# A change to a kernel

A Trainium2 kernel in Tile for eight cores. Each change is traced through the code before it is run; then its result is given, and at the end why.

## The inputs

From the reference program:

~~~python
D_MODEL = 1024
BATCH = 1
SEQ = 256
DEPTH = 2
CHUNK = 64
EPS = 1e-6
F_MIN = 1e-6
DKA = 128
HA = D_MODEL // DKA
WA = HA * DKA
HB = 8
DKB = D_MODEL // HB
DVB = 2 * DKB
WB_QK = HB * DKB
WB_V = HB * DVB
ROPE_BASE = 10000.0
RET_GN_EPS = 1e-5
NC = 64
HC = D_MODEL // NC
WC = HC * NC
W_LORA = 64
A_LORA = 64
RWKV_GN_EPS = 64e-5
C_SHIFT = 3 * WC + 2 * W_LORA + 2 * A_LORA
IN_SIZES = (WA, WA, WA, WA, WA,
            WB_QK, WB_QK, WB_V, WB_V,
            C_SHIFT, WC,
            3 * D_MODEL)
IN_OFFSETS = tuple(int(v) for v in np.cumsum(IN_SIZES)[:-1])
N_IN = int(sum(IN_SIZES))
kernel_name = "hybrid_hgrn2_retention_rwkv7_bidir"
_first_inputs = setup_float32
_narrow_inputs = setup_float32
~~~

The reference program's inputs, by name, type and shape, before any split over the cores:

~~~text
x: bfloat16 [1, 256, 1024]
norm_g: bfloat16 [2, 1024]
w_in: bfloat16 [2, 1024, 18688]
hgrn_lb_logits: bfloat16 [2, 2, 1024]
hgrn_norm_g: bfloat16 [2, 8, 128]
ret_norm_g: bfloat16 [2, 8, 256]
ret_norm_b: bfloat16 [2, 8, 256]
rwkv_mu: bfloat16 [2, 2, 3328]
rwkv_w0: bfloat16 [2, 2, 1024]
rwkv_w_lora_b: bfloat16 [2, 2, 64, 1024]
rwkv_a0: bfloat16 [2, 2, 1024]
rwkv_a_lora_b: bfloat16 [2, 2, 64, 1024]
rwkv_k_k: bfloat16 [2, 1024]
rwkv_k_a: bfloat16 [2, 1024]
rwkv_r_k: bfloat16 [2, 1024]
rwkv_ln_g: bfloat16 [2, 16, 64]
rwkv_ln_b: bfloat16 [2, 16, 64]
w_branch_a: bfloat16 [2, 1024, 1024]
w_branch_b: bfloat16 [2, 2048, 1024]
w_branch_c: bfloat16 [2, 1024, 1024]
w_out: bfloat16 [2, 1024, 1024]
final_norm_g: bfloat16 [1024]
~~~

## The kernel

This version passes the check below. Parts that the changes do not touch are left out, as marked.

~~~python
import numpy as np
from concourse import mybir
import concourse.bass as bass
A = mybir.AluOpType
F = mybir.ActivationFunctionType
BF = mybir.dt.bfloat16
F32 = mybir.dt.float32
U16 = mybir.dt.uint16
D = 1024
T = 256
OFF_A = 0
OFF_B = 5120
# ... lines 13 to 16 left out
GRP = [list(range(8))]
# ... lines 18 to 39 left out
    for li, hs in enumerate((16, 8)):
# ... lines 41 to 58 left out
def kernel(tc, ins, outs):
    nc = tc.nc
    V_, S_, G_, PE_ = nc.vector, nc.scalar, nc.gpsimd, nc.tensor
# ... lines 62 to 65 left out
    with es:
        cp = es.enter_context(tc.sbuf_pool(name="cp", bufs=1))
# ... lines 68 to 73 left out
        def sb(shape, dt=BF, tag=None, pool=None):
            uid[0] += 1
            return (pool or sp).tile(list(shape), dt, name=f"{tag}_{uid[0]}", tag=tag)
# ... lines 77 to 79 left out
        def ps(shape, dt=F32):
            return _ps(pc_, "pc", shape, dt)
        def psa(shape, dt=F32):
            return _ps(pa_, "pa", shape, dt)
        def psj(shape, dt=F32):
            return _ps(pj, "pj", shape, dt)
# ... lines 86 to 106 left out
        x_tok = sb([128, 2, 1024], BF, "T2")
# ... lines 108 to 112 left out
                        t=sb([128, 8, 384], BF, "wt", wp), b=sb([128, 8, 512], BF, "wb", wp),
# ... lines 114 to 156 left out
        W = [weight_tiles(), None]
        wl0 = weight_loads(0, W[0])
        def const(name, dt, shape, eng=None):
# ... lines 160 to 166 left out
        def vload(name, src, n, k=1):
# ... lines 168 to 173 left out
        ident = const("ident", BF, [128, 128])
# ... lines 175 to 195 left out
        bones = const("bones", BF, [128, 128])
# ... lines 197 to 202 left out
        for nm in ("rwkv_ln_g", "rwkv_ln_b", "hgrn_norm_g"):
# ... lines 204 to 207 left out
        vload("ngo", ins["norm_g"][:, own], 2)
# ... lines 209 to 215 left out
        dret = sb([128, 512], BF, "k_dret", cp)
        nc.sync.dma_start(out=dret[:], in_=dtab[ds(pid * 128, 128), :])
        next(wl0)
        fgb = sb([128, 128], BF, "fgb", cp)
        nc.gpsimd.dma_start(out=fgb[:], in_=ins["final_norm_g"][own].partition_broadcast(128))
        x_mine = sb([128, 2, 128], BF, "x_mine", cp)
        nc.sync.dma_start(out=x_mine[:], in_=xr[:, :, own])
        for _ in wl0:
            pass
        ones = sb([128, 128], BF, "ones", cp)
        V_.memset(ones[:], 1.0)
        onesf = sb([128, 256], F32, "onesf", cp)
        V_.memset(onesf[:], 1.0)
        epst = {}
        for i, e in enumerate((1e-6, 1e-5, 64e-5, 1e-12, 1.0)):
            t = sb([128, 1], F32, f"eps{i}", cp)
            V_.memset(t[:], e)
            epst[e] = t
        Pt = sb([128, 5, 258], BF, "Pt", cp)
        V_.memset(Pt[:], 0.0)
        pfc = sb([128, 2, 258], F32, "pfc", cp)
        V_.memset(pfc[:], 0.0)
        pfa = sb([128, 2, 258], F32, "pfa", cp)
        G_.memset(pfa[:], 0.0)
        NT0_ = sb([128, 2, 4, 64], BF, "NTZ", cp)
        G_.memset(NT0_[:], 0.0)
        SK = [sb([128, 2, 4, 64], BF, f"SK{k}", cp) for k in range(3)]
        for k in range(3):
            G_.memset(SK[k][:], 0.0)
        smk = sb([128, 6, 2, 32], BF, "smk", cp)
        G_.memset(smk[:], 0.0)
        N0 = sb([128, 2, 4, 64], BF, "NZ", cp)
# ... lines 248 to 256 stand in the diff
            t = sb(src.shape, F32, tag)
            act(t[:], src, F.Ln, bias=epst[eps][:], scale=scale)
            act(dst, t[:], F.Exp, scale=-0.5)
        wz = sb([128, 256], BF, "wz", cp)
        V_.memset(wz[:], 0.0)
        def warm(n, rhs):
            t = ps([128, 256])
            for _ in range(n):
                PE_.matmul(t[:], lhsT=wz[:, 0:128], rhs=rhs, start=True, stop=True)
        warm(15, wz[:])
        ss0 = sb([128, 2], F32, "ss0")
        scr = sb([128, 1024], BF, "T3")
        scr2 = sb([128, 1024], BF, "T1")
        act(scr[:], x_tok[:, 0, :], F.Square, accum_out=ss0[:, 0:1])
        V_.scalar_tensor_tensor(scr2[:], x_tok[:, 1, :], 1.0, x_tok[:, 1, :], A.mult, A.mult, accum_out=ss0[:, 1:2])
        rs0 = sb([128, 2], F32, "rs0")
        rsqrt(rs0[:], ss0[:], 1.0 / D, 1e-6)
        table("sigmoid_and_others")
        dgr = sb([128, 2, 128], BF, "dgr")
        for b in range(2):
            V_.tensor_scalar(dgr[:, b, :], ident[:], rs0[:, b:b + 1], None, A.mult)
        vec = sb([128, 20, 16], F32, "vec", cp)
        def vprep(s0, s1, n):
            vps = psa([128, s1 - s0, n], BF)
            for s in range(s0, s1):
                PE_.transpose(vps[:, s - s0, :], rows[0:n, s, :], ident[0:n, 0:n])
            V_.tensor_copy(vec[:, s0:s1, 0:n], vps[:])
        def vc(name, off=0):
            i = vidx[name]
            return vec[:, i, off:off + 1]
        vprep(0, 1, 16)
        hT = sb([128, 8, 256], BF, "hT")
        for kk in range(8):
            tp = ps([128, 256])
            for b in range(2):
                PE_.matmul(tp[:, b * 128:(b + 1) * 128], lhsT=x_tok[:, b, kk * 128:(kk + 1) * 128], rhs=dgr[:, b, :], start=True, stop=True)
            if kk % 2:
                V_.tensor_scalar(hT[:, kk, :], tp[:], vc("ng", kk), None, A.mult)
            else:
                S_.activation(hT[:, kk, :], tp[:], F.Copy, scale=vc("ng", kk))
        vprep(1, 6, 4)
        vprep(6, 8, 4)
        muc = sb([128, 5, 2], F32, "muc", cp)
        mv = vec[:, 1:6, 0:4].rearrange("p i (l d) -> p i l d", l=2)
        V_.tensor_add(muc[:].unsqueeze(3), mv[:, :, :, 0:1], mv[:, :, :, 1:2])
        V_.tensor_scalar(muc[:], muc[:], -1.0, 1.0, A.mult, A.add)
        na0 = sb([128, 4], F32, "na0", cp)
        V_.tensor_scalar(na0[:], vec[:, vidx["rwkv_a0"], 0:4], -1.0, None, A.mult)
        dg = [sb([128, 5, 3, 128], BF, f"dg{l}", cp) for l in range(2)]
        def make_dg(l, eng):
            for i in (3, 4, 1, 0, 2):
                eng.tensor_scalar(dg[l][:, i, 0, :], ident[:], muc[:, i, l:l + 1], None, A.mult)
                eng.tensor_scalar(dg[l][:, i, 1, :], ident[:], vc(f"mu{i}", 2 * l), None, A.mult)
                eng.tensor_scalar(dg[l][:, i, 2, :], ident[:], vc(f"mu{i}", 2 * l + 1), None, A.mult)
        make_dg(0, V_)
        make_dg(1, G_)
        HP = [slice(0, 64), slice(64, 128)]
        rest = {}
        def late_consts():
# ... lines 316 to 318 left out
            lbv = sb([128, 2, 2], F32, "lbv", cp)
            oml = sb([128, 2, 2], F32, "oml", cp)
            noml = sb([128, 2, 2], F32, "noml", cp)
            fml = sb([128, 2, 2], F32, "fml", cp)
            V_.memset(lbv[:], 0.0)
            lbd = sb([128, 2], F32, "lbd", cp)
            V_.tensor_sub(lbd[:], vec[:, lbl, 2:4], vec[:, lbl, 0:2])
            act(lbv[:, 1, :], lbd[:], F.Sigmoid)
            V_.tensor_scalar(oml[:], lbv[:], -1.0, 1.0, A.mult, A.add)
            V_.tensor_scalar(noml[:], lbv[:], 1.0, -1.0, A.mult, A.add)
            V_.tensor_scalar(fml[:], lbv[:], -1.0, 1e-6, A.mult, A.add)
            nka = sb([128, 2], F32, "nka", cp)
            V_.tensor_scalar(nka[:], vec[:, vidx["rwkv_k_a"], 0:2], -1.0, None, A.mult)
            idb = sb([128, 64], BF, "idb", cp)
            for h in range(2):
                V_.tensor_copy(idb[HP[h], :], ident[HP[h], HP[h]])
            swp = sb([128, 128], BF, "swp", cp)
            V_.tensor_copy(swp[:, 0:64], ident[:, 64:128])
            V_.tensor_copy(swp[:, 64:128], ident[:, 0:64])
            rest.update(lbv=lbv, oml=oml, noml=noml, fml=fml, nka=nka, swp=swp, idb=idb)
# ... lines 339 to 349 stand in the diff
            w = W[l]
# ... lines 351 to 359 stand in the diff
                    yield 131
            def shift(dst, i):
                PE_.matmul(dst, lhsT=dg[l][:, i, 0, :], rhs=Pt[:, i, 1:257], start=True, stop=False)
                PE_.matmul(dst, lhsT=dg[l][:, i, 1, :], rhs=Pt[:, i, 0:256], start=False, stop=False)
                PE_.matmul(dst, lhsT=dg[l][:, i, 2, :], rhs=Pt[:, i, 2:258], start=False, stop=True)
            def gate_part(k, sp_, i0):
                n = len(sp_)
                b = psj([128, n, 256])
                for j, (g, c0) in enumerate(sp_):
                    yield from projg(b[:, j, :], w[g], c0)
                gx = sb([128, n, 256], BF, f"gx{k % 2}")
# ... lines 371 to 374 left out
                gt = sb([128, n, 256], BF, f"gate{k}")
# ... lines 376 to 378 left out
                for j in range(n):
                    gate[i0 + j] = gt[:, j, :]
            def a_level(s, cv_, QK, X):
# ... lines 382 to 385 left out
                ref = cv[:, :, :, 0, s - 1:s].to_broadcast([128, 2, nb, s])
                G_.tensor_tensor(dv[:, :, :, 0, :], ref, cv[:, :, :, 0, :], A.subtract)
                G_.tensor_tensor(dv[:, :, :, 1, :], cv[:, :, :, 1, :], ref, A.subtract)
# ... lines 389 to 397 left out
                X[s] = xt
            def upto(g, n):
                for _ in range(n):
                    c_ = next(g, None)
                    if c_ is None:
                        return
                    yield c_
            def background():
                oml, noml, fml, lbv = (rest[k] for k in ("oml", "noml", "fml", "lbv"))
                b1 = psj([128, 2, 256])
                yield from projg(b1[:, 0, :], w["a"], 128)
                yield from projg(b1[:, 1, :], w["a"], 256)
# ... lines 410 to 415 left out
                V_.tensor_scalar(xa[:, 0:2, :], b1[:], -40.0, None, A.max)
                sig(slice(0, 2))
                b2 = psj([128, 256])
# ... lines 419 to 431 left out
                X = {}
# ... lines 433 to 514 left out
                mb = psj([128, 2, 256])
                for e in range(2):
                    PE_.matmul(mb[:, 0, :], lhsT=ones[:], rhs=obs[:, e, :], start=e == 0, stop=e == 1)
                    yield 131
                cb = sb([128, 2, 256], BF, "cenb")
                for e in range(2):
                    V_.scalar_tensor_tensor(cb[:, e, :], mb[:, 0, :], -1.0 / 256, obs[:, e, :], A.mult, A.add)
                sqb = sb([128, 2, 256], BF, "sqb")
                S_.activation(sqb[:], cb[:], F.Square)
                GB = sb([128, 2, 256], BF, "GB")
                HB = sb([128, 2, 256], BF, "HB")
                for e in range(2):
                    V_.tensor_scalar(GB[:, e, :], gate[1 + e], vc(f"ret_norm_g{e}", l), None, A.mult)
                    V_.tensor_scalar(HB[:, e, :], gate[1 + e], vc(f"ret_norm_b{e}", l), None, A.mult)
                V_.tensor_tensor(GB[:], cb[:], GB[:], A.mult)
                GA = sb([128, 256], BF, "GA")
                V_.tensor_scalar(GA[:], gate[0], vc("hgrn_norm_g", l), None, A.mult)
                ST = psa([128, 2, 256])
                x128 = X[128]
# ... lines 534 to 536 left out
                for s in (64, 32):
                    for n in range(128 // s):
                        o = 2 * s * n
                        b, po = o // 128, o % 128
                        lo, hi = slice(o, o + s), slice(o + s, o + 2 * s)
                        PE_.matmul(ST[po:po + s, b, hi], lhsT=X[s][:, 0, lo], rhs=X[s][:, 0, hi], start=True, stop=True, tile_position=(0, po))
                        PE_.matmul(ST[po + s:po + 2 * s, b, lo], lhsT=X[s][:, 1, hi], rhs=X[s][:, 1, lo], start=True, stop=True, tile_position=(0, po + s))
                    yield 220
                yield from upto(g2, 4)
                for g in range(8):
                    q, b = g % 4, g // 4
                    qs = slice(32 * q, 32 * q + 32)
                    PE_.matmul(ST[qs, b, 32 * g:32 * g + 32], lhsT=ident[qs, qs], rhs=dsum[qs, b, :], start=True, stop=True, tile_position=(32 * q, 32 * q))
                yield 220
                stb = sb([128, 2, 256], BF, "stb")
                S_.activation(stb[:], ST[:], F.Copy)
                yield from upto(g2, 4)
                for e in range(2):
                    PE_.matmul(mb[:, 1, :], lhsT=ones[:], rhs=sqb[:, e, :], start=e == 0, stop=e == 1)
                yield 262
                rsb = sb([128, 256], BF, "rsb")
                rsqrt(rsb[:], mb[:, 1, :], 1.0 / 256, 1e-5, "rsqb")
                yb = sb([128, 2, 256], BF, "yb")
                V_.tensor_tensor(yb[:], GB[:], rsb[:].unsqueeze(1).to_broadcast([128, 2, 256]), A.mult)
                ybo = sb([128, 2, 256], BF, "ybo")
                V_.tensor_tensor(ybo[:], yb[:], HB[:], A.add)
                R["send"]("b", ybo[:].rearrange("p a t -> p (a t)"))
                oa = psa([128, 256])
                for jb in range(2):
                    PE_.matmul(oa[:], lhsT=tok[:, jb, 0:128], rhs=stb[:, jb, :], start=jb == 0, stop=jb == 1)
                yield 262
                sqa = sb([128, 256], BF, "sqa")
                S_.activation(sqa[:], oa[:], F.Square)
                oag = sb([128, 256], BF, "oag")
                V_.tensor_tensor(oag[:], oa[:], GA[:], A.mult)
                yield from upto(g2, 6)
                msa = psa([128, 256])
# ... lines 574 to 585 stand in the diff
            def fg(on):
                if on:
                    hp[0] = tc.high_priority(offset=4000)
                    hp[0].__enter__()
                else:
                    hp[0].__exit__(None, None, None)
                    hp[0] = None
            def bg(ns):
                fg(False)
                debt[0] += ns
                while debt[0] > 0:
                    c_ = next(BG, None)
                    if c_ is None:
                        debt[0] = 0
                        break
                    debt[0] -= c_
                fg(True)
# ... lines 603 to 639 stand in the diff
                bm = sb([128, 2, 2], F32, "bm")
                for d in range(2):
                    V_.tensor_tensor_scan(pfc[:, d, 1:257], onesf[:], sw[:, d, :], 0.0, A.mult, A.add)
                V_.tensor_scalar(bm[:, 0, :], pfc[:, :, 128:129].rearrange("p d o -> p (d o)"), KAP, None, A.mult)
                V_.tensor_scalar(bm[:, 1, :], pfc[:, :, 128:129].rearrange("p d o -> p (d o)"), -KAP, None, A.mult)
                if l == 0:
                    late_consts()
                s10 = ps([128, 2, 256])
                shift(s10[:, 1, :], 1)
                LA = ps([128, 2, 256])
                for d in range(2):
# ... lines 651 to 653 left out
                kkr = sb([128, 256], BF, "kkr")
                V_.tensor_scalar(kkr[:], s10[:, 1, :], vc("rwkv_k_k", l), None, A.mult)
                sqk = sb([128, 256], BF, "sqk")
                S_.activation(sqk[:], s10[:, 1, :], F.Square, scale=vc("rwkv_k_k", l))
                kbf = sb([128, 256], BF, "kbf")
                S_.activation(kbf[:], s10[:, 1, :], F.Copy)
                table("natural_log_exp_and_others")
                proj(b1[:, 0, :], w["c"], 0)
                V_.tensor_copy(Pt[:, 0, 1:257], b1[:, 0, :])
                ssk = ps([128, 256])
                PE_.matmul(ssk[:], lhsT=bones[:], rhs=sqk[:], start=True, stop=True)
                inv = sb([128, 256], BF, "invk")
                rsqrt(inv[:], ssk[:], 1.0, 1e-12, "rsqk")
# ... lines 667 to 669 left out
                b2 = psj([128, 256])
                proj(b2[:], w["c"], 256)
                V_.tensor_copy(Pt[:, 2, 1:257], b2[:])
                shift(s10[:, 0, :], 0)
                rbf = sb([128, 256], BF, "rbf")
                S_.activation(rbf[:], s10[:, 0, :], F.Copy)
                BKD = sb([128, 2, 2, 256], BF, "BKD")
                an = sb([128, 2, 256], BF, "an")
                V_.tensor_scalar(an[:], ca[:], -1.0, None, A.add)
                tk = sb([128, 2, 256], BF, "tk")
                V_.tensor_scalar(tk[:], ca[:], rest["nka"][:, l:l + 1], 1.0, A.mult, A.add)
                kk_ = sb([128, 256], BF, "kk_")
                V_.tensor_tensor(kk_[:], kkr[:], inv[:], A.mult)
# ... lines 683 to 687 left out
                V_.tensor_tensor(BKD[:, :, 0, :], an[:], kk_[:].unsqueeze(1).to_broadcast([128, 2, 256]), A.mult)
                for d in range(2):
                    V_.tensor_tensor(XBK[:, d, 0], BKD[:, d, 0], EK[d], A.mult)
                    V_.tensor_tensor(XZR[:, d, 0, :], EZ[d], kk_[:], A.mult)
                bg(4200)
                nps = ps([128, 2, 4, 64])
                tps = ps([128, 2, 4, 64])
# ... lines 695 to 709 left out
                vfm = sb([128, 256], BF, "vfm")
# ... lines 711 to 722 left out
                for j in range(6):
# ... lines 724 to 726 left out
                    for d in range(2):
                        if j < 5:
                            if j != 4:
                                p1 = ps([128, 4, 64])
                            p2 = ps([128, 4, 2, 64])
                            for c in range(4):
                                for h in range(2):
                                    if j == 0:
                                        mmh(p2[HP[h], c, 0, :], N[HP[h], d, c, :], NT0_[HP[h], d, c, :], h)
                                    elif j == 4:
                                        mmh(p2[HP[h], c, 1, :], N[HP[h], d, c, :], NP[HP[h], d, c, 1, :], h)
                                    else:
                                        mmh(p2[HP[h], c], N[HP[h], d, c, :], NP[HP[h], d, c].rearrange("p a t -> p (a t)"), h)
                            for c in range(4):
                                for h in range(2):
                                    nt = NT0_[HP[h], d, c, :] if j == 0 else NP[HP[h], d, c, 0, :]
                                    mmh(p2[HP[h], c, 0, :] if j == 4 else p1[HP[h], c, :], nt, N[HP[h], d, c, :], h)
                            if j < 4:
                                S_.activation(NPn[:, d, :, 0, :], p2[:, :, 0, :], F.Copy)
                            if j == 4:
                                S_.activation(Nn[:, d], p2[:, :, 0, :], F.Copy)
                            elif d == 0:
                                V_.tensor_copy(Nn[:, d], p1[:])
                            else:
                                S_.activation(Nn[:, d], p1[:], F.Copy)
                            if j == 0:
                                V_.tensor_tensor(NPn[:, d, :, 1, :], NT0_[:, d], idb[:].unsqueeze(1).to_broadcast([128, 4, 64]), A.add)
                            else:
                                V_.tensor_tensor(NPn[:, d, :, 1, :], p2[:, :, 1, :], NP[:, d, :, 1, :], A.add)
                        else:
                            p2 = ps([128, 4, 64])
                            for c in range(4):
                                for h in range(2):
                                    mmh(p2[HP[h], c, :], N[HP[h], d, c, :], NP[HP[h], d, c, 1, :], h)
                            V_.tensor_tensor(NPn[:, d, :, 1, :], p2[:], NP[:, d, :, 1, :], A.add)
                        if d == 0:
                            if j in (1, 2, 3):
                                zr_scores(j - 1)
                                pass
                        else:
                            if j == 2:
                                vt = ps([128, 4, 64])
                                for c in range(4):
                                    for h in range(2):
                                        mmh(vt[HP[h], c, :], vfm[HP[h], ck(c)], cenm[HP[h], HP[h]], h)
                                vtk = sb([128, 4, 64], BF, "vtk")
                                S_.activation(vtk[:], vt[:], F.Copy)
                            if j == 4:
                                xt_ps = ps([128, 2, 2, 3, 64], BF)
                                for dd in range(2):
                                    for m in range(2):
                                        for s in range(3):
                                            c = s if dd == 0 else 3 - s
                                            for h in range(2):
                                                PE_.transpose(xt_ps[HP[h], dd, m, s, :], XBK[HP[h], dd, m, ck(c)], ident[HP[h], HP[h]], tile_position=(64 * h, 64 * h))
                                XT = sb([128, 2, 2, 3, 64], BF, "XT")
                                for dd in range(2):
                                    S_.activation(XT[:, dd], xt_ps[:, dd], F.Copy)
                            bg(1900)
                    N, NP = Nn, NPn
                    if j == 1:
                        ks = sb([128, 256], BF, "ksum")
# ... lines 789 to 795 stand in the diff
                def cc_(s, d):
# ... lines 797 to 803 stand in the diff
                    if sf_ > 0:
                        t.append((Ss[sf_ - 1], (0,), None, 0))
                    if sb_ > 0:
                        t.append((Ss[sb_ - 1], (1,), None, 1))
                    if c == 0:
                        t[3], t[-1] = t[-1], t[3]
                    if c == 3:
                        t[2], t[-1] = t[-1], t[2]
                    return t
                def o_mm(c, k0, k1):
                    ts = o_terms(c)
                    for k in range(k0, min(k1, len(ts))):
# ... lines 816 to 826 stand in the diff
                        for h in range(2):
                            mmh(B[HP[h], 0, d, :], KZ[HP[h], d, c, :], vtk[HP[h], c, :], h, True, s == 0)
                            if s > 0:
# ... lines 830 to 840 stand in the diff
                    V_.tensor_copy(U[:, s], B[:, 1])
                    if s < 3:
                        bg(450)
                        for d in range(2):
                            for h in range(2):
                                mmh(B[HP[h], 2, d, :], XT[HP[h], d, 1, s, :], vtk[HP[h], cc_(s, d), :], h, True, False)
                                mmh(B[HP[h], 2, d, :], XT[HP[h], d, 0, s, :], U[HP[h], s, d, :], h, False, True)
                        Ss[s] = sb([128, 2, 64], BF, f"Sb{s}")
                        if s == 0:
# ... lines 850 to 1012 stand in the diff
~~~

## The check

Each version is built for the chip and then run in the instruction-level simulator with its race detector on. The run must end, and the outputs must be finite and agree with the reference within bounds. A version can fail by a data race, a semaphore race, a deadlock, NaN or inf, wrong values, a read of memory that it has not written, or a refusal by the build. The simulator fills memory that was never written with NaN and refuses most reads of bytes that still belong to an earlier tile. Tile gives a tile its slot at its first write; tiles of one tag take their slots in the order in which the code first writes them, while other ready work may be reordered; a deadlock over slots is found when the kernel is built.

## Change 1, to the kernel above

~~~diff
--- before.py
+++ after.py
@@ -248,9 +248,9 @@
         G_.memset(N0[:], 0.0)
         Nb = [sb([128, 2, 4, 64], BF, f"Nb{z}", cp) for z in range(2)]
         NPb = [sb([128, 2, 4, 2, 64], BF, f"NPb{z}", cp) for z in range(2)]
-        msgf = sb([128, 132], F32, "msg", cp)
-        msg = msgf[:].bitcast(BF)
-        V_.memset(msgf[:], 0.0)
+        msgs = [sb([128, 66], F32, f"msg{i}", cp) for i in range(2)]
+        for i in range(2):
+            V_.memset(msgs[i][:], 0.0)
         iz = sb([128, 384], BF, "iz", cp)
         V_.memset(iz[:], 0.0)
         def rsqrt(dst, src, scale, eps, tag="rsq_t"):
@@ -339,11 +339,9 @@
         def late_vec():
             vprep(12, nslot[0], 2)
             G_.tensor_copy(iz[:, 128:256], ident[:])
-        def gather(dst, src, pat):
-            with tc.collective(replica_groups=GRP, shared_outs=[dst], sems=1) as cc:
-                (recv,) = cc.sems
-                cc.remote_dma_broadcast_einops(dst, src, remote_sem=recv, repeat=pat)
-                cc.wait_inc(recv, 16, acquire=[dst])
+        def pv(t, i):
+            v = t.rearrange("p (a b) -> p a b", a=4)
+            return v[:, 0:4:3, :] if i else v[:, 1:3, :]
         def mmh(o, lhsT, rhs, h, start=True, stop=True):
             PE_.matmul(o, lhsT=lhsT, rhs=rhs, start=start, stop=stop, tile_position=(64 * h, 64 * h))
         def layer(l, hT, finish, first=None):
@@ -351,9 +349,9 @@
             R = {}
             gate = [None] * 7
             R["gate"] = gate
-            def proj(dst, wt, c0, src=None):
+            def proj(dst, wt, c0):
                 for kk in range(8):
-                    PE_.matmul(dst, lhsT=wt[:, kk, c0:c0 + 128], rhs=(src or hT)[:, kk, 0:256], start=kk == 0, stop=kk == 7)
+                    PE_.matmul(dst, lhsT=wt[:, kk, c0:c0 + 128], rhs=hT[:, kk, :], start=kk == 0, stop=kk == 7)
             def projg(dst, wt, c0):
                 for kk in range(8):
                     PE_.matmul(dst, lhsT=wt[:, kk, c0:c0 + 128], rhs=hT[:, kk, :], start=kk == 0, stop=kk == 7)
@@ -574,12 +572,28 @@
                 PE_.matmul(msa[:], lhsT=ones[:], rhs=sqa[:], start=True, stop=True)
                 yield 131
                 rsa = sb([128, 256], BF, "rsa")
-                rsqrt(rsa[:], msa[:], 1.0 / 128, 1e-6, "rsqa")
+                rsqrt(rsa[:], msa[:], 1.0 / 128, 1e-6, "rsqk")
                 yao = sb([128, 256], BF, "yao")
                 V_.tensor_tensor(yao[:], oag[:], rsa[:], A.mult)
                 R["send"]("a", yao[:])
                 yield from g2
                 yield from g3
+                yg = R["yg"]
+                pb = psj([128, 256])
+                for r in range(16):
+                    PE_.matmul(pb[:], lhsT=w["br"][:, 8 + r, :], rhs=yg["b"][:, r // 2, (r % 2) * 256:(r % 2) * 256 + 256], start=r == 0, stop=r == 15)
+                    yield 131
+                mb_ = sb([128, 256], BF, "rbf")
+                V_.tensor_tensor(mb_[:], pb[:], gate[5], A.mult)
+                pa = psj([128, 256])
+                for r in range(8):
+                    PE_.matmul(pa[:], lhsT=w["br"][:, r, :], rhs=yg["a"][:, r, :], start=r == 0, stop=r == 7)
+                    yield 131
+                ma_ = sb([128, 256], BF, "kk_")
+                V_.tensor_tensor(ma_[:], pa[:], gate[4], A.mult)
+                m1 = sb([128, 256], BF, "invk")
+                V_.tensor_tensor(m1[:], ma_[:], mb_[:], A.add)
+                R["m1"] = m1
             BG = background()
             debt = [0]
             hp = [None]
@@ -603,37 +617,42 @@
             def ck(c):
                 return slice(64 * c, 64 * c + 64)
             def chain_c():
-                src = first["xg"] if first else hT
-                def evac(i, p, eng):
-                    if first:
-                        V_.tensor_tensor(Pt[:, i, 1:257], p, first["rsx"][:], A.mult)
-                    elif eng is S_:
-                        S_.activation(Pt[:, i, 1:257], p, F.Copy)
-                    else:
-                        V_.tensor_copy(Pt[:, i, 1:257], p)
                 b0 = psj([128, 2, 256])
-                proj(b0[:, 0, :], w["c"], 384, src)
+                b1 = psj([128, 2, 256])
+                s34 = ps([128, 2, 256])
                 if first:
-                    first["rs"]()
-                evac(3, b0[:, 0, :], S_)
-                proj(b0[:, 1, :], w["c"], 512, src)
-                evac(4, b0[:, 1, :], V_)
-                s34 = ps([128, 2, 256])
-                shift(s34[:, 0, :], 3)
+                    rsx = first["rsx"]
+                    for i in range(2):
+                        for k, (dst, c0) in enumerate(((b0[:, 0, :], 384), (b0[:, 1, :], 512), (b1[:, 1, :], 128))):
+                            for kk in range(8):
+                                PE_.matmul(pv(dst, i), lhsT=w["c"][:, kk, c0:c0 + 128], rhs=first["xg"][:, i, kk, 0:128], start=kk == 0, stop=kk == 7)
+                            if k == 1 - i:
+                                first["rs"](i)
+                            if i:
+                                V_.tensor_tensor(Pt[:, (3, 4, 1)[k], 1:257], dst, rsx[:], A.mult)
+                            if i and k == 1:
+                                shift(s34[:, 0, :], 3)
+                else:
+                    proj(b0[:, 0, :], w["c"], 384)
+                    S_.activation(Pt[:, 3, 1:257], b0[:, 0, :], F.Copy)
+                    proj(b0[:, 1, :], w["c"], 512)
+                    V_.tensor_copy(Pt[:, 4, 1:257], b0[:, 1, :])
+                    shift(s34[:, 0, :], 3)
                 th = sb([128, 256], BF, "th")
                 act(th[:], s34[:, 0, :], F.Tanh)
-                b1 = psj([128, 2, 256])
-                proj(b1[:, 1, :], w["c"], 128, src)
-                evac(1, b1[:, 1, :], V_)
                 if first:
                     first["hT"]()
+                else:
+                    proj(b1[:, 1, :], w["c"], 128)
+                    V_.tensor_copy(Pt[:, 1, 1:257], b1[:, 1, :])
+                R["open"]()
                 shift(s34[:, 1, :], 4)
                 ac = sb([128, 256], BF, "ac")
                 V_.tensor_copy(ac[:], s34[:, 1, :])
                 LW = ps([128, 2, 256])
                 for d in range(2):
                     PE_.matmul(LW[:, d, :], lhsT=wlb[:, l, d, :], rhs=th[:], start=True, stop=True)
-                sw = sb([128, 2, 256], F32, "sw")
+                sw = sb([128, 2, 256], F32, "dl1")
                 ca = sb([128, 2, 256], BF, "ca")
                 for d in range(2):
                     act(sw[:, d, :], LW[:, d, :], F.Sigmoid, bias=vc("rwkv_w0", 2 * l + d))
@@ -789,7 +808,7 @@
                         G_.tensor_tensor(ks[:], BKD[:, 0, 1, :], BKD[:, 1, 1, :], A.add)
                         rr = sb([128, 256], BF, "rr")
                         G_.tensor_scalar(rr[:], rbf[:], vc("rwkv_r_k", l), None, A.mult)
-                        qq = sb([128, 256], BF, "qq")
+                        qq = rr
                         G_.tensor_tensor(qq[:], rr[:], ks[:], A.mult)
                 PTf = NP
                 KZ, BR, KR = SK
@@ -797,7 +816,33 @@
                     return s if d == 0 else 3 - s
                 U = sb([128, 4, 2, 64], BF, "U")
                 Ss = [None] * 3
-                oc = [None, None]
+                oc = {}
+                bps = ps([128, 256])
+                PE_.matmul(bps[:], lhsT=bones[:], rhs=qq[:], start=True, stop=True)
+                bon = sb([128, 256], BF, "bon")
+                V_.tensor_tensor(bon[:], bps[:], vfm[:], A.mult)
+                GC = sb([128, 256], BF, "sqk")
+                V_.tensor_scalar(GC[:], gate[3], vc("rwkv_ln_g", l), None, A.mult)
+                HC = sb([128, 256], BF, "kkr")
+                V_.scalar_tensor_tensor(HC[:], bon[:], vc("rwkv_ln_b", l), gate[3], A.add, A.mult)
+                cgs = [sb([128, 2, 64], BF, f"cgc{i}") for i in range(2)]
+                sqs = [sb([128, 2, 64], BF, f"sqc{i}") for i in range(2)]
+                def gn_in(i):
+                    for j, src in enumerate((oc[1],) if i == 0 else (oc[0], oc[3])):
+                        sl = slice(0, 2) if i == 0 else slice(j, j + 1)
+                        v = src[:].rearrange("p (a b) -> p a b", b=64)
+                        S_.activation(sqs[i][:, sl], v, F.Square)
+                        V_.tensor_tensor(cgs[i][:, sl], v, pv(GC[:], i)[:, sl], A.mult)
+                def gn_out(i):
+                    vps = ps([128, 128])
+                    PE_.matmul(vps[:], lhsT=bones[:], rhs=sqs[i][:].rearrange("p a b -> p (a b)"), start=True, stop=True)
+                    rst = sb([128, 128], F32, f"rstc{i}")
+                    rsqrt(rst[:], vps[:], 1.0 / 64, 64e-5, f"rsqc{i}")
+                    y1 = sb([128, 2, 64], BF, f"yc1{i}")
+                    V_.tensor_tensor(y1[:], cgs[i][:], rst[:].rearrange("p (a b) -> p a b", b=64), A.mult)
+                    yc = sb([128, 2, 64], BF, f"yc{i}")
+                    V_.tensor_tensor(yc[:], y1[:], pv(HC[:], i), A.add)
+                    R["send"](f"c{i}", yc[:].rearrange("p a b -> p (a b)"))
                 def o_terms(c):
                     sf_, sb_ = c, 3 - c
                     t = [(vtk, (c,), KR[:, 0], None), (vtk, (c,), KR[:, 1], None), (U, (sf_, 0), BR[:, 0], None), (U, (sb_, 1), BR[:, 1], None)]
@@ -816,11 +861,8 @@
                         a_, ix, sc_, d = ts[k]
                         for h in range(2):
                             rhs = XZR[HP[h], d, 1, ck(c)] if sc_ is None else sc_[HP[h], c, :]
-                            mmh(oc[c // 2][HP[h], (c % 2) * 64:(c % 2) * 64 + 64], a_[(HP[h],) + ix + (slice(0, 64),)], rhs, h, k == 0, k == len(ts) - 1)
+                            mmh(oc[c][HP[h], (c == 2) * 64:(c == 2) * 64 + 64], a_[(HP[h],) + ix + (slice(0, 64),)], rhs, h, k == 0, k == len(ts) - 1)
                 for s in range(4):
-                    if s == 3:
-                        oc[0] = ps([128, 128])
-                        oc[1] = ps([128, 128])
                     B = ps([128, 3, 2, 64])
                     for d in range(2):
                         c = cc_(s, d)
@@ -830,11 +872,9 @@
                                 mmh(B[HP[h], 0, d, :], XZR[HP[h], d, 0, ck(c)], Ss[s - 1][HP[h], d, :], h, False, True)
                     wt_ = sb([128, 2, 64], BF, f"wt{s % 2}")
                     V_.tensor_copy(wt_[:], B[:, 0])
+                    bg(450)
                     if s == 3:
-                        o_mm(1, 0, 9)
-                        o_mm(2, 0, 9)
-                    else:
-                        bg(450)
+                        gn_out(0)
                     for d in range(2):
                         for h in range(2):
                             mmh(B[HP[h], 1, d, :], PTf[HP[h], d, cc_(s, d), 1, :], wt_[HP[h], d, :], h)
@@ -850,163 +890,152 @@
                             V_.tensor_copy(Ss[s][:], B[:, 2])
                         else:
                             V_.tensor_tensor(Ss[s][:], B[:, 2], Ss[s - 1][:], A.add)
-                        bg(450)
+                        if s == 2:
+                            oc[1] = oc[2] = ps([128, 128])
+                            o_mm(1, 0, 9)
+                            o_mm(2, 0, 9)
+                            gn_in(0)
+                        else:
+                            bg(450)
                     else:
-                        o_mm(0, 0, 4)
-                        o_mm(3, 0, 4)
-                        bps = ps([128, 256])
-                        PE_.matmul(bps[:], lhsT=bones[:], rhs=qq[:], start=True, stop=True)
-                        bon = sb([128, 256], BF, "bon")
-                        V_.tensor_tensor(bon[:], bps[:], vfm[:], A.mult)
-                        o_mm(0, 4, 9)
-                        o_mm(3, 4, 9)
-                GC = sb([128, 256], BF, "GC")
-                V_.tensor_scalar(GC[:], gate[3], vc("rwkv_ln_g", l), None, A.mult)
-                HC = sb([128, 256], BF, "HC")
-                V_.scalar_tensor_tensor(HC[:], bon[:], vc("rwkv_ln_b", l), gate[3], A.add, A.mult)
-                sq = sb([128, 256], BF, "sqc")
-                cg = sb([128, 256], BF, "cgc")
-                vps = ps([128, 256])
-                for i in range(2):
-                    hs = slice(128 * i, 128 * i + 128)
-                    S_.activation(sq[:, hs], oc[i][:], F.Square)
-                    V_.tensor_tensor(cg[:, hs], oc[i][:], GC[:, hs], A.mult)
-                bg(400)
-                for i in range(2):
-                    hs = slice(128 * i, 128 * i + 128)
-                    PE_.matmul(vps[:, hs], lhsT=bones[:], rhs=sq[:, hs], start=True, stop=True)
-                rst = sb([128, 256], F32, "rstc")
-                rsqrt(rst[:], vps[:], 1.0 / 64, 64e-5)
-                y1 = sb([128, 256], BF, "yc1")
-                V_.tensor_tensor(y1[:], cg[:], rst[:], A.mult)
-                yc = sb([128, 256], BF, "yc")
-                V_.tensor_tensor(yc[:], y1[:], HC[:], A.add)
-                return yc
-            yg = {"a": sb([128, 8, 256], BF, "T1"), "b": sb([128, 8, 512], BF, "ygb"), "c": sb([128, 8, 256], BF, "T2")}
-            with tc.collective(replica_groups=GRP, shared_outs=[yg[k][:] for k in "bac"], sems=3) as cc:
-                csem = dict(zip("bac", cc.sems))
+                        for c in (0, 3):
+                            oc[c] = ps([128, 64])
+                            o_mm(c, 0, 4)
+                        for c in (0, 3):
+                            o_mm(c, 4, 9)
+                gn_in(1)
+                gn_out(1)
+            blk = ExitStack()
+            def open_block():
+                yg = {"a": sb([128, 8, 256], BF, "T1"), "b": sb([128, 8, 512], BF, "ygb")}
+                for k, tg in (("c", "T2"), ("m", "T3"), ("x", "XG")):
+                    t = sb([128, 2, 8, 128], BF, tg) if k != "x" else sb([128, 2, 8, 66], F32, tg)
+                    R[k] = t
+                    for i in range(2):
+                        yg[f"{k}{i}"] = t[:, i]
+                names = ("b", "a", "c0", "c1", "m0", "m1", "x0", "x1")
+                cc = blk.enter_context(tc.collective(replica_groups=GRP, shared_outs=[yg[k][:] for k in names], sems=8))
+                csem = dict(zip(names, cc.sems))
                 def send(k, src):
                     cc.remote_dma_broadcast_einops(yg[k][:], src, remote_sem=csem[k], repeat="R p f -> S p R f")
                     cc.wait_inc(csem[k], 16, acquire=[yg[k][:]])
                 R["send"] = send
-                fg(True)
-                yc = chain_c()
-                send("c", yc[:])
-                fg(False)
-                for _ in BG:
-                    pass
+                R["yg"] = yg
+            R["open"] = open_block
+            fg(True)
+            chain_c()
+            fg(False)
+            for _ in BG:
+                pass
             if l == 0:
                 W[1] = weight_tiles()
                 rest["wl1"] = weight_loads(1, W[1])
-                for _ in range(7):
+                for _ in range(9):
                     next(rest["wl1"])
-            pa = [ps([128, 256]) for _ in range(3)]
-            for r in range(16):
-                PE_.matmul(pa[1][:], lhsT=w["br"][:, 8 + r, :], rhs=yg["b"][:, r // 2, (r % 2) * 256:(r % 2) * 256 + 256], start=r == 0, stop=r == 15)
-            mb_ = sb([128, 256], BF, "mxb")
-            V_.tensor_tensor(mb_[:], pa[1][:], gate[5], A.mult)
-            for r in range(8):
-                PE_.matmul(pa[0][:], lhsT=w["br"][:, r, :], rhs=yg["a"][:, r, :], start=r == 0, stop=r == 7)
-            ma_ = sb([128, 256], BF, "mxa")
-            V_.tensor_tensor(ma_[:], pa[0][:], gate[4], A.mult)
-            warm(7, ma_[:])
-            m1 = sb([128, 256], BF, "m1")
-            V_.tensor_tensor(m1[:], ma_[:], mb_[:], A.add)
-            for r in range(8):
-                PE_.matmul(pa[2][:], lhsT=w["br"][:, 24 + r, :], rhs=yg["c"][:, r, :], start=r == 0, stop=r == 7)
-            mc = sb([128, 256], BF, "mc")
-            V_.tensor_tensor(mc[:], pa[2][:], gate[6], A.mult)
-            mx = sb([128, 256], BF, "mx")
-            V_.tensor_tensor(mx[:], mc[:], m1[:], A.add)
-            warm(14, mx[:])
+            for i in range(2):
+                pcx = ps([128, 2, 64])
+                for r in range(8):
+                    PE_.matmul(pcx[:].rearrange("p a b -> p (a b)"), lhsT=w["br"][:, 24 + r, :], rhs=R["c"][:, i, r, :], start=r == 0, stop=r == 7)
+                mc = sb([128, 2, 64], BF, f"mc{i}")
+                V_.tensor_tensor(mc[:], pcx[:], pv(gate[6], i), A.mult)
+                mx = sb([128, 2, 64], BF, f"mx{i}")
+                V_.tensor_tensor(mx[:], mc[:], pv(R["m1"][:], i), A.add)
+                R["send"](f"m{i}", mx[:].rearrange("p a b -> p (a b)"))
             po_mm = finish(w)
-            mg = sb([128, 8, 256], BF, "T3")
-            gather(mg[:], mx[:], "R p f -> S p R f")
-            return po_mm(mg)
+            warm(10, wz[:])
+            po_mm(R["m"], R["send"])
+            blk.close()
+            return R["x"]
         PEONLY = {mybir.EngineType.PE}
+        xhi = sb([128, 2, 128], BF, "xhi", cp)
+        xlo = sb([128, 2, 128], BF, "xlo", cp)
         def finish0(w):
-            po = ps([128, 256])
-            PE_.matmul(po[:], lhsT=x_mine[:, 0, :], rhs=iz[:, 128:384], start=True, stop=False)
-            PE_.matmul(po[:], lhsT=x_mine[:, 1, :], rhs=iz[:, 0:256], start=False, stop=False)
-            def mm(mg):
-                for r in range(8):
-                    PE_.matmul(po[:], lhsT=w["o"][:, r, :], rhs=mg[:, r, :], start=False, stop=r == 7)
-                xs = sb([128, 256], BF, "xsq")
-                S_.activation(xs[:], po[:], F.Square)
-                V_.tensor_scalar(msg[:, 0:256], po[:], vc("ngo", 1), None, A.mult)
-                fs = ps([128, 2])
-                for b in range(2):
-                    PE_.matmul(fs[:, b:b + 1], lhsT=xs[:, b * 128:b * 128 + 128], rhs=ones[:, 0:1], start=True, stop=True)
-                V_.tensor_copy(msgf[:, 128:130], fs[:])
-                warm(21, msg[:, 0:256])
-                return po
+            po = [ps([128, 128]) for _ in range(2)]
+            izb = iz[:].rearrange("p (a b) -> p a b", b=64)
+            for i, (r0, r1) in enumerate(((izb[:, 3:5], izb[:, 1:3]), (izb[:, 2:6:2], izb[:, 1:4:2]))):
+                pw = po[i][:].rearrange("p (a b) -> p a b", b=64)
+                PE_.matmul(pw, lhsT=x_mine[:, 0, :], rhs=r0, start=True, stop=False)
+                PE_.matmul(pw, lhsT=x_mine[:, 1, :], rhs=r1, start=False, stop=False)
+            def mm(mg, send):
+                for i in range(2):
+                    for r in range(8):
+                        PE_.matmul(po[i][:], lhsT=w["o"][:, r, :], rhs=mg[:, i, r, :], start=False, stop=r == 7)
+                for i in range(2):
+                    xs = sb([128, 128], BF, f"xsq{i}")
+                    S_.activation(xs[:], po[i][:], F.Square)
+                    V_.tensor_scalar(msgs[i][:, 0:64].bitcast(BF), po[i][:], vc("ngo", 1), None, A.mult)
+                    fs = ps([128, 1])
+                    PE_.matmul(fs[:], lhsT=xs[:], rhs=ones[:, 0:1], start=True, stop=True)
+                    V_.tensor_copy(msgs[i][:, 64:65], fs[:])
+                    send(f"x{i}", msgs[i][:])
+                for i in range(2):
+                    S_.activation(xhi[:, i], po[i][:], F.Copy)
+                    V_.tensor_tensor(xlo[:, i], po[i][:], xhi[:, i], A.subtract)
+                warm(14, wz[:])
             return mm
         with tc.manual_schedule(engines=PEONLY):
-            po0 = layer(0, hT, finish0)
-        xgf = sb([128, 8, 132], F32, "T3")
-        gather(xgf[:], msgf[:], "R p f -> S p R f")
+            xgf = layer(0, hT, finish0)
         xg = xgf[:].bitcast(BF)
-        xhi = sb([128, 256], BF, "xhi", cp)
-        xlo = sb([128, 256], BF, "xlo", cp)
-        S_.activation(xhi[:], po0[:], F.Copy)
-        V_.tensor_tensor(xlo[:], po0[:], xhi[:], A.subtract)
-        fss = sb([128, 2], F32, "fss")
-        V_.tensor_reduce(fss[:], xgf[:, :, 128:130].rearrange("p r b -> p b r"), axis=mybir.AxisListType.X, op=A.add)
-        frs = sb([128, 2], F32, "frs")
-        rsqrt(frs[:], fss[:], 1.0 / D, 1e-6)
+        dgr1 = []
+        for i in range(2):
+            fss = sb([128, 1], F32, f"ffs{i}")
+            V_.tensor_reduce(fss[:], xgf[:, i, :, 64:65].rearrange("p r o -> p (r o)"), axis=mybir.AxisListType.X, op=A.add)
+            frs = sb([128, 1], F32, f"ffr{i}")
+            rsqrt(frs[:], fss[:], 1.0 / D, 1e-6, f"ffl{i}")
+            dgr1.append(sb([128, 128], BF, f"dgx{i}"))
+            V_.tensor_scalar(dgr1[i][:], ident[:], frs[:], None, A.mult)
         table("sigmoid_and_others")
-        dgr1 = sb([128, 2, 128], BF, "dgr")
-        for b in range(2):
-            V_.tensor_scalar(dgr1[:, b, :], ident[:], frs[:, b:b + 1], None, A.mult)
         rsx = sb([128, 256], BF, "rsx")
         hT1 = sb([128, 8, 256], BF, "hT")
-        def rs_mm():
-            rsp = ps([128, 256])
-            for b in range(2):
-                PE_.matmul(rsp[:, b * 128:b * 128 + 128], lhsT=ones[:], rhs=dgr1[:, b, :], start=True, stop=True)
-            V_.tensor_copy(rsx[:], rsp[:])
-        for k, sl in (("t", (slice(0, 1), slice(0, 1), slice(0, 256, 128))), ("b", (slice(0, 1), slice(0, 1), slice(0, 512, 128))),
+        def rs_mm(i):
+            rsp = ps([128, 2, 64])
+            PE_.matmul(rsp[:].rearrange("p a b -> p (a b)"), lhsT=ones[:], rhs=dgr1[i][:], start=True, stop=True)
+            V_.tensor_copy(pv(rsx[:], i), rsp[:])
+        for k, sl in (("b", (slice(0, 1), slice(0, 1), slice(0, 512, 128))),
                       ("m", (slice(0, 1), slice(0, 1), slice(0, 512, 128))), ("a", (slice(0, 1), slice(0, 1), slice(384, 385))),
                       ("o", (slice(0, 1), slice(0, 1), slice(0, 1)))):
             n = len(range(*sl[2].indices(512)))
-            G_.tensor_copy(W[1][k][sl], xg[0:1, 0:1, 0:n])
-        G_.tensor_copy(W[1]["br"][0:1, 0:32:8, 0:1], xg[0:1, 0:4, 0:1])
+            G_.tensor_copy(W[1][k][sl], xg[0:1, 1, 0:1, 0:n])
+        G_.tensor_copy(W[1]["br"][0:1, 0:32:8, 0:1], xg[0:1, 1, 0:4, 0:1])
         for _ in rest["wl1"]:
             pass
         def make_hT1():
-            for r in range(0, 8, 2):
-                V_.tensor_tensor(hT1[:, r:r + 2, :], xg[:, r:r + 2, 0:256], rsx[:].unsqueeze(1).to_broadcast([128, 2, 256]), A.mult)
-        fmsg = [sb([128, 66], F32, f"fmsg{b}", cp) for b in range(2)]
-        for b in range(2):
-            V_.memset(fmsg[b][:], 0.0)
-        fint = sb([128, 2, 8, 66], F32, "T1")
-        fin = [fint[:, b] for b in range(2)]
+            hv = hT1[:].rearrange("p k (a b) -> p k a b", a=4)
+            rv = rsx[:].rearrange("p (o a b) -> p o a b", o=1, a=4)
+            for r in range(0, 8, 4):
+                for i in range(2):
+                    sl = slice(0, 4, 3) if i else slice(1, 3)
+                    V_.tensor_tensor(hv[:, r:r + 4, sl, :], xg[:, i, r:r + 4, 0:128].rearrange("p k (a b) -> p k a b", b=64), rv[:, :, sl, :].to_broadcast([128, 4, 2, 64]), A.mult)
         def finish1(w):
             po = [ps([128, 128]) for _ in range(2)]
             for b in range(2):
-                bs = slice(128 * b, 128 * b + 128)
-                PE_.matmul(po[b][:], lhsT=xhi[:, bs], rhs=ident[:], start=True, stop=False)
-                PE_.matmul(po[b][:], lhsT=xlo[:, bs], rhs=ident[:], start=False, stop=False)
-            def mm(mg):
+                PE_.matmul(po[b][:], lhsT=xhi[:, b], rhs=ident[:], start=True, stop=False)
+                PE_.matmul(po[b][:], lhsT=xlo[:, b], rhs=ident[:], start=False, stop=False)
+            def mm(mg, send):
                 for b in range(2):
-                    bs = slice(128 * b, 128 * b + 128)
                     for r in range(8):
-                        PE_.matmul(po[b][:], lhsT=mg[:, r, bs], rhs=w["o"][:, r, :], start=False, stop=r == 7)
-                    xs = sb([128, 128], BF, f"fsq{b}")
-                    S_.activation(xs[:], po[b][:], F.Square, accum_out=fmsg[b][:, 64:65])
-                    V_.tensor_tensor(fmsg[b][:, 0:64].bitcast(BF), po[b][:], fgb[:], A.mult)
-                with tc.collective(replica_groups=GRP, shared_outs=fin, sems=2) as cc:
-                    for b in range(2):
-                        cc.remote_dma_broadcast_einops(fin[b], fmsg[b][:], remote_sem=cc.sems[b], repeat="R p f -> S p R f")
-                        cc.wait_inc(cc.sems[b], 16, acquire=[fin[b]])
+                        PE_.matmul(po[b][:], lhsT=mg[:, b, r, :], rhs=w["o"][:, r, :], start=False, stop=r == 7)
+                    xs = sb([128, 128], BF, f"xsq{b}")
+                    S_.activation(xs[:], po[b][:], F.Square, accum_out=msgs[b][:, 64:65])
+                    V_.tensor_tensor(msgs[b][:, 0:64].bitcast(BF), po[b][:], fgb[:], A.mult)
+                    send(f"x{b}", msgs[b][:])
             return mm
         with tc.manual_schedule(engines=PEONLY):
-            layer(1, hT1, finish1, dict(xg=xg, rs=rs_mm, rsx=rsx, hT=make_hT1))
+            fin = layer(1, hT1, finish1, dict(xg=xg, rs=rs_mm, rsx=rsx, hT=make_hT1))
         ot = sb([128, 2, 8, 128], BF, "T2")
+        frs = []
         for b in range(2):
             fss = sb([128, 1], F32, f"ffs{b}")
-            V_.tensor_reduce(fss[:], fin[b][:, :, 64:65].rearrange("p r o -> p (r o)"), axis=mybir.AxisListType.X, op=A.add)
-            frs = sb([128, 1], F32, f"ffr{b}")
-            rsqrt(frs[:], fss[:], 1.0 / D, 1e-6, f"ffl{b}")
-            V_.tensor_scalar(ot[:, b], fin[b][:, :, 0:64].bitcast(BF), frs[:], None, A.mult)
-            nc.sync.dma_start(out=out[0, b * 128:b * 128 + 128, :], in_=ot[:, b].rearrange("p r n -> p (r n)"))
+            if b:
+                S_.activation(sb([128, 8], F32, "ffj")[:], fin[:, b, :, 64:65].rearrange("p r o -> p (r o)"), F.Copy, accum_out=fss[:])
+            else:
+                V_.tensor_reduce(fss[:], fin[:, b, :, 64:65].rearrange("p r o -> p (r o)"), axis=mybir.AxisListType.X, op=A.add)
+            frs.append(sb([128, 1], F32, f"ffr{b}"))
+            rsqrt(frs[b][:], fss[:], 1.0 / D, 1e-6, f"ffl{b}")
+            V_.tensor_scalar(ot[:, b], fin[:, b, :, 0:64].bitcast(BF), frs[b][:], None, A.mult)
+            ob_ = ot[:, b].rearrange("p r n -> p (r n)")
+            if b == 0:
+                nc.sync.dma_start(out=out[0, 64:192, :], in_=ob_)
+            else:
+                nc.sync.dma_start(out=out[0, 0:64, :], in_=ob_[0:64])
+                nc.scalar.dma_start(out=out[0, 192:256, :], in_=ob_[64:128])
~~~

### Trace

**Step 1. Hunks in order.**
- `msgf` [128,132] F32 becomes two `msgs[i]` [128,66].
- `gather` goes. `pv(t, i)` picks columns 64..191 for i=0, and 0..63 with 192..255 for i=1.
- `proj` loses `src`.
- `rsa` scratch takes tag `rsqk`. The b and a merges move into `background`, under tags `rbf`, `kk_`, `invk`.
- `chain_c`: layer 1's first projections run per window. `sw` takes tag `dl1`. `R["open"]()` opens the collective.
- `qq = rr` becomes in place.
- `oc` becomes a dict. The bonus, GC and HC move before the s loop. `gn_in`/`gn_out` run per window, with sends c0 and c1.
- One collective with 8 semaphores covers b, a, c, m, x. Tag `XG` is new.
- finish0, layer 1 setup, finish1 and the output go per window.

**Step 2. Does the window algebra hold in finish0?** `iz` is zero, identity, zero, so `izb` has six blocks of 64: blocks 2 and 3 are the identity halves.
- i=0: `izb[:, 3:5]` gives tokens 64..127 then zero. `izb[:, 1:3]` gives zero then tokens 128..191. Window 64..191 is right.
- i=1: `izb[:, 2:6:2]` is blocks 2,4, tokens 0..63 then zero. `izb[:, 1:4:2]` is blocks 1,3, zero then 192..255.

This matches `pv`. At the end, `out[0, 64:192, :]` and the halves `ob_[0:64]`, `ob_[64:128]` use the same order.

**Step 3. Can the new accumulation groups lose has_written bits?** `b0` is [128,2,256] F32, 2048 B, one bank. In layer 1 each (i, k) runs eight matmuls with start at kk=0 and stop at kk=7 before the next group opens. The Trainium skill's PSUM page says a first_mm matmul clears bits, not data, over the bank and written quadrants. Window 0's closed sums therefore survive window 1's start. `oc[1] = oc[2]` share a tile: `o_mm(1, 0, 9)` finishes before `o_mm(2, 0, 9)` starts. `oc[0]` and `oc[3]` are interleaved (terms 0..3 of both, then the rest), but each has its own `ps` tile and two live tiles never share a bank. The h halves occupy different quadrants.

**Step 4. Are the o terms written when o_mm runs at s == 2?** For c=1, sf=1 and sb=2 need U[1], U[2], Ss[0], Ss[1]. For c=2 they are U[2], U[1], Ss[1], Ss[0]. `V_.tensor_copy(U[:, s], B[:, 1])` at s=2 precedes the call. For c=0 at s=3, U[3] and Ss[2] exist. Its five terms end with the swapped `t[3], t[-1]`, so U[3] comes last. c=3 mirrors this through `t[2]`.

**Step 5. Is `rsx` complete before evacuation?** i=0: `rs(0)` at k=1. i=1: `rs(1)` at k=0, before `if i:` multiplies. Both halves are therefore written. `shift(s34[:, 0, :], 3)` comes at i=1, k=1, after Pt[:,3] was written at k=0. `s34` is requested before the `rsp` tiles but written after them. A slot comes at first write, so that order is harmless.

**Step 6. Are list entries set before they are read?** GC now reads `gate[3]` before the s loop, while `gate_part` fills it from the generator. The printed calls `bg(4200)` and twelve `bg(1900)` grant 27000 before that point. At 131 per matmul, twelve projections of eight cost 12576. Token products and scores add several thousand, so the gates should be filled near 19000. Lines 433 to 514 are left out, so this is an estimate with margin. `R["yg"]` and `R["send"]` are set by `R["open"]()`, before the first printed `bg`. `R["m1"]` follows the drain `for _ in BG`.

**Step 7. Do shared tags deadlock?** PE runs in code order.
- `mb_` on `rbf`: `rbf`'s last printed read is `rr` at j=1, with about 11800 granted by then, below the generator's length before its tail.
- `ma_` on `kk_`: the printed reads of `kk_` precede `bg(4200)`.
- `m1` on `invk`: `inv` is read only into `kk_`. `m1` lasts until `mx`, and layer 1's `inv` comes later.
- GC on `sqk`, HC on `kkr`: their old tiles were consumed early.
- `sw` on `dl1`: its readers are the two printed scans. `dl1`'s other writer is not printed.

`qq = rr` is one elementwise read and write at equal addresses.

**Step 8. Does XG get overwritten across cores?** Layer 1's `open_block` takes tag `XG` while `xgf` sits there. `first["hT"]()` is coded before `R["open"]()`, and the five marker copies are coded earlier still, so every printed read of `xg` precedes the new collective. Each message has its own semaphore, awaited at 16, so two messages in flight cannot fill each other's count. T3 is free of `scr` and T2 of `x_tok` by dependency. Shapes fit: dst [128,8,128] for src [128,128], and [128,8,66] for `msgs`.

**Step 9. Could the marker copies overwrite loaded weights?** The prefetch goes from 7 to 9 loads, and `t` leaves the marker list. A tile already loaded and then marked would hold a bad word. The removal of `t` agrees with two more loads being issued, but the order in `weight_loads` is left out, so nothing printed shows a fault.

**Step 10. Operand rules and space.** Each new V_ instruction has at most one PSUM input: `xlo` reads `po` and SBUF `xhi`, and `cgs` reads `v` and SBUF GC. The G_ copies touch only SBUF. Writes into `msgs` go through a BF bitcast in SBUF. `make_hT1` multiplies shapes [128,4,2,64] with at most three free dimensions. In space, XG adds 4224 B, while T1 and T3 fall from 4224 to 4096. Freed: `sw` 2048, `rsqa` 1024, `fmsg` 528, and `qq`, GC, HC, `mxa`, `mxb`, `m1` at 512 each. On these figures the space falls by about 2,700 B.

**Step 11. Does PSUM slot pressure hang?** At s=3, B, `vps`, `oc[0]` and `oc[3]` can be live; before, B, two `oc` and `bps` were. finish0 holds two `po` plus `fs` in turn, and the later `xhi` and `xlo` reads wait on no later PE work. Pool sizes are unprinted, but the old peak of four covers this one.

**Step 12. Weighing.** Nothing certain was found. The riskiest new access is the remote write into XG in layer 1, closed by `first["hT"]()` standing before `R["open"]()`. Remaining doubts are the unseen load order and the collective entered inside a high-priority scope that is left first. The forecast is a pass.

Verdict before the run: it passes the check (chance of passing: 72 in 100).

### Result

The version passed the check.

## Why change 1 passed

A near version read memory that it had not written, or went out of bounds:

~~~text
concourse.bass_interp.WorkerFailure: Worker process crashed during simulation: 1 (exit code 1), 2 (exit code 1), 3 (exit code 1), 4 (exit code 1), 5 (exit code 1), 6 (exit code 1), 7 (exit code 1), 8 (exit code 1)
Worker 1 raised RuntimeError: Attempt to read data for sbuf tensor rsx_290_1610 (id: 207) accessed memory that's partially uninitialized
(The other workers' errors are in this exception's `raised`, and on stderr.)
~~~

From that version to this one:

~~~diff
--- before.py
+++ after.py
@@ -625,8 +625,8 @@
                     for i in range(2):
                         for k, (dst, c0) in enumerate(((b0[:, 0, :], 384), (b0[:, 1, :], 512), (b1[:, 1, :], 128))):
-                            if k == 2 - i:
-                                first["rs"](i)
                             for kk in range(8):
                                 PE_.matmul(pv(dst, i), lhsT=w["c"][:, kk, c0:c0 + 128], rhs=first["xg"][:, i, kk, 0:128], start=kk == 0, stop=kk == 7)
+                            if k == 1 - i:
+                                first["rs"](i)
                             if i:
                                 V_.tensor_tensor(Pt[:, (3, 4, 1)[k], 1:257], dst, rsx[:], A.mult)
~~~

The near version broke at `rsx`. `rs_mm(i)` now fills only one window per call, through `V_.tensor_copy(pv(rsx[:], i), rsp[:])`: columns 64..191 for i=0, then 0..63 and 192..255 for i=1. The evacuation `V_.tensor_tensor(Pt[:, (3, 4, 1)[k], 1:257], dst, rsx[:], A.mult)` reads all 256 columns, first at i=1, k=0.

The line `if k == 1 - i:` after the eight matmuls keeps this right. It calls `rs(0)` at i=0, k=1 and `rs(1)` at i=1, k=0, just before that multiply.

The near version tested `k == 2 - i` ahead of the matmuls, so `rs(1)` came only at i=1, k=1. The multiply at k=0 then read a tile of which only columns 64..191 had been written. Its message names `rsx_290_1610` as "partially uninitialized". It does not name the reading instruction. The only other printed read of `rsx` is in `make_hT1`, which is called after the loop, when both windows are written in either version, so the faulting read is this multiply at i=1, k=0.

The deciding rule, that every column must be written in code order before it is read, comes from the code and the message. No ordering wait could repair a write coded after its read.

On a chip. No chip run of this version is shown, and a pass in the simulator leaves that open.

The trace in hindsight. The forecast was right. Step 5 decided it: it ran both windows and placed `rs(1)` "at k=0, before `if i:` multiplies", exactly what the near version lacked. Steps 6 and 7 miscount the grants. `bg(1900)` is indented under the `else:` of `if d == 0:`, so it runs once per `j`: six calls, not twelve. The printed calls before GC therefore grant 4200 + 6 x 1900 = 15600, not 27000, and 8000 by the `rr` read at j=1, not about 11800. Step 7's conclusion about `rbf` survives the lower figure. Step 6's margin does not: its "near 19000" is a guess, and it exceeds 15600, so the printed calls do not show that `gate[3]` is filled in time; only the pass does. Its 12576 recounts. Step 10 also overstates one point: column 64 of `msgs` is written as F32 without the bitcast, which is harmless. Steps 7, 9, 10 and 11 lean on left-out lines: other users of `dl1`, the order in `weight_loads`, the size of `dl1`, and the pool sizes. The pass settles, for this build and simulator run, the doubts on gate filling, load order, slot pressure and the collective entered inside the high-priority scope.

To carry over. When a change splits the filling of one tile into windows, find the first read that spans the whole tile and check by loop index that every window's write is coded before it.
